# A change to a kernel

A Trainium2 kernel in raw Bass. Each change is traced through the code before it is run; then its result is given, and at the end why.

## The inputs

From the reference program:

~~~python
D_MODEL = 1024
BATCH = 1
SEQ = 1024
DEPTH = 1
N_MEM = 256
EPS = 1e-6
NEG_INF = -1e30
Q_BLOCK = 128
MLA_HEADS = 8
MLA_NOPE = 64
MLA_ROPE = 32
MLA_V = 64
MLA_Q_RANK = 256
MLA_KV_RANK = 128
ROPE_THETA = 10000.0
NSA_HEADS = 8
NSA_KV_GROUPS = 2
NSA_HD = 64
CMP_LEN = 32
CMP_STRIDE = 16
CMP_HIDDEN = 128
SLC_LEN = 64
SLC_TOPK = 16
WIN = 512
FORCE_SCORE = 1e9
REL_BUCKETS = 32
REL_MAX_EXACT = 16
REL_MAX_DIST = 512
MEM_HEADS = 4
MEM_HD = 64
N_EXPERTS = 32
TOP_K = 4
D_FF = 1024
SWIGLU_LIMIT = 7.0
SWIGLU_ALPHA = 1.702
MOE_BLOCK = 128
D_MIX = MLA_HEADS * MLA_V + NSA_HEADS * NSA_HD
IN_SPLIT_SIZES = (MLA_Q_RANK, MLA_KV_RANK, MLA_ROPE, NSA_HEADS * NSA_HD) + (NSA_KV_GROUPS * NSA_HD,) * 6 + (3 * NSA_HEADS,)
IN_COLS = sum(IN_SPLIT_SIZES)
kernel_name = "hymba_mla_nsa_t5bias_memxattn_gptoss_moe"
~~~

The reference program's inputs, by name, type and shape:

~~~text
x: float32 [1, 1024, 1024]
mem: float32 [1, 256, 1024]
g_attn_norm: float32 [1, 1024]
w_in: float32 [1, 1024, 1720]
g_cq: float32 [1, 256]
w_uq: float32 [1, 256, 768]
g_ckv: float32 [1, 128]
w_ukv: float32 [1, 128, 1024]
g_q_mla: float32 [1, 96]
g_k_mla: float32 [1, 96]
cmp_k_pos: float32 [1, 32, 64]
cmp_k_w1: float32 [1, 32, 64, 128]
cmp_k_w2: float32 [1, 128, 64]
cmp_v_pos: float32 [1, 32, 64]
cmp_v_w1: float32 [1, 32, 64, 128]
cmp_v_w2: float32 [1, 128, 64]
g_q_nsa: float32 [1, 64]
g_k_nsa: float32 [1, 64]
rel_table: float32 [32, 8]
g_out_mla: float32 [1, 512]
g_out_nsa: float32 [1, 512]
w_out: float32 [1, 1024, 1024]
g_mem_norm: float32 [1, 1024]
g_mem_src: float32 [1, 1024]
w_mq: float32 [1, 1024, 256]
w_mkv: float32 [1, 1024, 512]
g_mq: float32 [1, 64]
g_mk: float32 [1, 64]
w_mo: float32 [1, 256, 1024]
g_moe_norm: float32 [1, 1024]
router_w: float32 [1, 1024, 32]
router_b: float32 [1, 32]
w_gate_up: float32 [1, 32, 1024, 2048]
b_gate_up: float32 [1, 32, 2048]
w_down: float32 [1, 32, 1024, 1024]
b_down: float32 [1, 32, 1024]
~~~

## The kernel

This version passes the check below. Parts that the changes do not touch are left out, as marked.

~~~python
from contextlib import ExitStack
import numpy as np
import concourse.bass as bass
from concourse import mybir
F32 = mybir.dt.float32
U32 = mybir.dt.uint32
I32 = mybir.dt.int32
ALU = mybir.AluOpType
ACT = mybir.ActivationFunctionType
AX = mybir.AxisListType
P = 128
D = 1024
S = 1024
NT = S // P
KD = D // P
EPS = 1e-6
NEG = -1e30
HM, NOPE, ROPE, VD = 8, 64, 32, 64
QK = NOPE + ROPE
QR, KVR = 256, 128
HN, G, HD = 8, 2, 64
HPG = HN // G
CMP_LEN, CMP_STRIDE, CMP_HID = 32, 16, 128
NCMP = (S - CMP_LEN) // CMP_STRIDE + 1
WIN = 512
BUCKETS, MAX_EXACT, MAX_DIST = 32, 16, 512
N_MEM, MH, MHD = 256, 4, 64
NE, TOPK, FF = 32, 4, 1024
LIMIT, ALPHA = 7.0, 1.702
IN_COLS = 1720
PCH = 430
C_CQ, C_CKV, C_KR, C_Q = 0, 256, 384, 416
C_KC, C_VC, C_KS, C_VS, C_KW, C_VW, C_GT = 928, 1056, 1184, 1312, 1440, 1568, 1696
REV = S + P
PASS = 256
# ... lines 36 to 38 left out
CREDIT = 8
def give_credit(eng, sems):
    for s in sems:
        eng.sem_inc(s, CREDIT)
class Chain:
    def __init__(self, eng, sem, turn=0, per=0):
        self.eng, self.sem, self.base, self.per, self.n = eng, sem, turn * per, per, 0
    def __call__(self, ins):
        ins.then_inc(self.sem, 1)
        self.n += 1
        self.eng.wait_ge(self.sem, CREDIT + self.base + self.n)
    def end(self):
        assert self.n == self.per, (self.n, self.per)
def bcast(ap, shape):
    return ap.to_broadcast(shape)
def hold(eng, sem):
    eng.sem_inc(sem)
class Env:
    pass
def add_tools(nc, e, ctx):
    e.sb = lambda n, s, d=F32: ctx.enter_context(nc.sbuf_tensor(n, s, d))
    e.sems, e.plain_sems = [], []
    def sem(name):
        e.sems.append(nc.alloc_semaphore(name=name))
        return e.sems[-1]
    def dma_sem(name):
        e.plain_sems.append(nc.alloc_semaphore(name=name))
        return e.plain_sems[-1]
    def clear_all():
        nc.clear_and_free_semaphores(e.sems + e.plain_sems)
# ... lines 69 to 71 left out
    e.sem = sem
    e.ps = ctx.enter_context(nc.psum_tensor("ps" + str(nc.next_id()), [P, 8, 512], F32))
    return e.sb, e.sem, e.ps
def stage_setup(nc, e):
    with ExitStack() as ctx:
        sb, sem, ps = add_tools(nc, e, ctx)
# ... lines 78 to 83 left out
        ident = sb("ident_s", [P, P])
        s_in, s_tab, s_rows, s_rowsum = sem("u_in"), sem("u_table"), sem("u_rows"), sem("u_row_done")
        s_out = sem("u_rev_stored")
        with nc.Block() as block:
            @block.gpsimd
            def _(pool):
                give_credit(pool, e.sems)
            @block.sync
            def _(sp):
# ... lines 93 to 95 left out
                sp.dma_start(ident[:, :], e.c_ident).then_inc(s_in, 16)
# ... lines 97 to 103 left out
            def _(dve):
                dve.memset(table[:, :], 0.0).then_inc(s_tab, 1)
                dve.wait_ge(s_in, CREDIT + 16 * 6)
                for k, neg in enumerate((negrow, negwin)):
                    dve.wait_ge(s_rows, CREDIT + k + 1)
                    dve.tensor_tensor(rev[:, k, :].rearrange("h (c n) -> h c n", c=3), ps[0:HN + 1, 0:3, 0:REV // 3],
                                      neg[:, :].rearrange("h (c n) -> h c n", c=3), ALU.add).then_inc(s_rowsum, 1)
# ... lines 111 to 114 left out
            def _(pe):
# ... lines 116 to 123 left out
                for half in range(2):
                    for j in range(8):
                        n = half * 8 + j
                        mm = pe.transpose(ps[:, 4 + n // 4, (n % 4) * NE:(n % 4 + 1) * NE],
                                          bgu[:, 2 * P * j + half:2 * P * (j + 1):2], ident[0:NE, 0:NE])
                mm.then_inc(s_rows, 1)
def stage_project(nc, e):
    with ExitStack() as ctx:
        sb, sem, ps = add_tools(nc, e, ctx)
        def pair(name, shape):
            return [sb(name + str(b), shape) for b in range(2)]
        w_in = sb("w_in", [P, KD, IN_COLS])
        w_uq = sb("w_uq", [P, 2, HM * QK])
        w_ukv = sb("w_ukv", [P, HM * (NOPE + VD)])
        ident = sb("ident_a", [P, P])
        g_x = sb("g_x", [P, KD])
        g_c = sb("g_c", [P, 3])
        g_qk = sb("g_qk", [P, 2 * HM, QK])
        g_qn = sb("g_qn", [P, HD])
        g_kn = sb("g_kn", [P, HD])
        inv_d = sb("inv_d", [P, 14])
        post = sb("post", [P, 14])
        post2 = sb("post2", [P, 16])
        eps = sb("eps_a", [P, 1])
        x = pair("x_a", [P, D])
        trig = pair("trig", [P, ROPE])
        sq = sb("sq_a", [P, IN_COLS])
        st = pair("st_a", [P, 4])
        xn = pair("xn_a", [P, D])
        hT = pair("hT_a", [P, KD, P])
        pr = pair("pr", [P, IN_COLS])
        st1 = pair("st1", [P, 14])
        cn = pair("cn", [P, 384])
        cT = pair("cT", [P, 3, P])
        qk = pair("qk", [P, 2 * HM, QK])
        sqk = sq[:, 0:2 * HM * QK].rearrange("p (h d) -> p h d", d=QK)
        st2 = pair("st2", [P, 16])
        ra = pair("ra", [P, 4, 2 * HM, 16])
        v_m = pair("v_m", [P, HM, VD])
        nq = pair("nq", [P, 768])
# ... lines 164 to 189 stand in the diff
                for dst, src in ((ident[:, :], e.c_ident), (w_in[:, :, :], e.w_in[0].rearrange("(k p) n -> p k n", p=P)),
                                 (w_uq[:, :, :], e.w_uq[0].rearrange("(k p) n -> p k n", p=P)), (w_ukv[:, :], e.w_ukv[0]),
                                 (inv_d[:, :], e.c_inv_d.partition_broadcast(P)), (post[:, :], e.c_post.partition_broadcast(P)),
                                 (post2[:, :], e.c_post2.partition_broadcast(P)),
                                 (g_qn[:, :], e.g_q_nsa[0].partition_broadcast(P)), (g_kn[:, :], e.g_k_nsa[0].partition_broadcast(P))):
                    sp.dma_start(dst, src).then_inc(s_w, 16)
                    n += 1
                for i in range(2 * HM):
                    sp.dma_start(g_qk[:, i, :], (e.g_q_mla if i < HM else e.g_k_mla)[0].partition_broadcast(P)).then_inc(s_w, 16)
                    n += 1
                with nc.allow_non_contiguous_dma("gain columns, once"):
                    for dst, src in ((g_x[:, :], e.g_attn_norm[0].rearrange("(k p) -> p k", p=P)),
                                     (g_c[:, 0:2], e.g_cq[0].rearrange("(k p) -> p k", p=P)),
                                     (g_c[:, 2:3], e.g_ckv[0].rearrange("(k p) -> p k", p=P))):
                        sp.dma_start(dst, src).then_inc(s_w, 16)
# ... lines 205 to 412 stand in the diff
        ident = sb("ident_c", [P, P])
        kcT = sb("kcT_all", [HD, 2, G, S])
        w1 = sb("w1", [HD, 2, CMP_LEN, CMP_HID])
        w2 = sb("w2", [CMP_HID, 2, HD])
        pos = sb("pos", [CMP_LEN, 2, HD])
        posT = sb("posT", [HD, 2, CMP_LEN])
        pb = sb("pb", [CMP_HID, 2])
        gk = sb("gk", [P, HD])
        eps = sb("eps_c", [P, 1])
        u = sb("u", [CMP_HID, 2, G * NCMP])
        hid = sb("hid", [CMP_HID, 2, G * NCMP])
        cc = sb("cc", [NCMP, 2 * G, HD])
        sq = sb("sq_c", [NCMP, G, HD])
        st = sb("st_c", [NCMP, G])
        kT = sb("kT_c", [HD, G, NCMP])
        s_in, s_ps, s_dv, s_act, s_out = (sem("c_" + n) for n in ("in", "pe", "dve", "act", "stored"))
        with nc.Block() as block:
            @block.gpsimd
            def _(pool):
                give_credit(pool, e.sems)
            @block.sync
            def _(sp):
                sp.dma_start(ident[:, :], e.c_ident).then_inc(s_in, 16)
                sp.dma_start(gk[:, :], e.g_k_nsa[0].partition_broadcast(P)).then_inc(s_in, 16)
                for i in range(2):
                    for g in range(G):
                        sp.dma_start(kcT[:, i, g, :], e.d_cn[i, g * HD:(g + 1) * HD, :]).then_inc(s_in, 16)
                for i, (a, b, c) in enumerate(((e.cmp_k_w1, e.cmp_k_w2, e.cmp_k_pos), (e.cmp_v_w1, e.cmp_v_w2, e.cmp_v_pos))):
                    sp.dma_start(w1[:, i, :, :], a[0].rearrange("l d f -> d l f")).then_inc(s_in, 16)
                    sp.dma_start(w2[:, i, :], b[0]).then_inc(s_in, 16)
                    sp.dma_start(pos[:, i, :], c[0]).then_inc(s_in, 16)
                sp.wait_ge(s_dv, CREDIT + 11)
                sp.dma_start(e.d_ck.rearrange("g d n -> d g n"), kT[:, :, :]).then_inc(s_out, 16)
                sp.dma_start(e.d_cv.rearrange("g n d -> n g d"), cc[:, G:, :]).then_inc(s_out, 16)
                sp.wait_ge(s_out, CREDIT + 32)
            @block.tensor
            def _(pe):
                pe.wait_ge(s_in, CREDIT + 16 * 12)
                for i in range(2):
                    mm = pe.transpose(ps[0:HD, 0, i * CMP_LEN:(i + 1) * CMP_LEN], pos[:, i, :], ident[0:CMP_LEN, 0:CMP_LEN])
# ... lines 453 to 467 left out
                for g in range(G):
                    mm = pe.transpose(ps[0:HD, 6, g * P:g * P + NCMP], cc[:, g, :], ident[0:NCMP, 0:NCMP])
                mm.then_inc(s_ps, 1)
            @block.scalar
            def _(act):
# ... lines 473 to 476 left out
                act.activation(st[:, :], st[:, :], ACT.Sqrt, bias=eps[0:NCMP, 0:1], scale=1.0 / HD).then_inc(s_act, 1)
            @block.vector
            def _(dve):
                n = [0]
                def step(ins):
                    ins.then_inc(s_dv, 1)
                    n[0] += 1
                    dve.wait_ge(s_dv, CREDIT + n[0])
                step(dve.memset(eps[:, :], EPS))
# ... lines 486 to 488 left out
                for i in range(2):
                    step(dve.tensor_copy(pb[:, i:i + 1], ps[:, 3 + i, 0:1]))
                    step(dve.tensor_scalar(u[:, i, :], ps[:, 1 + i, 0:G * NCMP], pb[:, i:i + 1], None, ALU.add))
# ... lines 492 to 494 left out
                step(dve.tensor_tensor(sq[:, :, :], cc[:, 0:G, :], cc[:, 0:G, :], ALU.mult))
                step(dve.tensor_reduce(st[:, :], sq[:, :, :], AX.X, ALU.add))
                dve.wait_ge(s_act, CREDIT + 3)
                dve.reciprocal(st[:, :], st[:, :]).then_inc(s_act, 1)
                dve.wait_ge(s_act, CREDIT + 4)
                dve.tensor_tensor(cc[:, 0:G, :], cc[:, 0:G, :], bcast(st[:, :].unsqueeze(2), [NCMP, G, HD]), ALU.mult).then_inc(s_act, 1)
                dve.wait_ge(s_act, CREDIT + 5)
                step(dve.tensor_tensor(cc[:, 0:G, :], cc[:, 0:G, :], bcast(gk[0:NCMP, :].unsqueeze(1), [NCMP, G, HD]), ALU.mult))
                dve.wait_ge(s_ps, CREDIT + 4)
                step(dve.tensor_copy(kT[:, :, :], ps[0:HD, 6, 0:G * P].rearrange("p (g n) -> p g n", g=G)[:, :, 0:NCMP]))
def stage_attend(nc, e):
# ... lines 506 to 520 left out
    with ExitStack() as ctx:
        sb, sem, ps = add_tools(nc, e, ctx)
        plain = e.dma_sem
        ident = sb("ident_t", [P, P])
# ... lines 525 to 531 left out
        gates = sb("gates", [P, NT, HN, 3])
# ... lines 533 to 541 left out
        s_s, s_m, s_p, s_o, s_y, s_dch = (plain("t_" + n) for n in ("scores", "max", "probs", "out", "y", "dve_chain"))
        s_oT, s_back = plain("t_out_copied"), plain("t_out_rows")
# ... lines 544 to 562 left out
        with nc.Block() as block:
# ... lines 564 to 567 left out
            def _(sp):
                def load_mla(hp):
# ... lines 570 to 572 left out
                    sp.dma_start(qm[:, k, :, :], e.d_qm[2 * hp:2 * hp + 2].rearrange("h d n -> d h n")).then_inc(s_lm[k], 16)
                    sp.dma_start(km[:, k, :, :], e.d_km[2 * hp:2 * hp + 2].rearrange("h d n -> d h n")).then_inc(s_lm[k], 16)
                    for h in range(2):
                        sp.dma_start(vm[:, k, h, :, :], e.d_vm[2 * hp + h].rearrange("(t p) d -> p t d", p=P)).then_inc(s_lm[k], 16)
                def load_nsa(hp):
                    k, g = hp % 2, hp // 2
                    sp.dma_start(qn[:, k, :], e.d_qn_flat[2 * hp:2 * hp + 2].rearrange("h d n -> (h d) n")).then_inc(s_ln[k], 16)
                    for h in range(2):
                        half = slice(h * HD, (h + 1) * HD)
                        sp.dma_start(kn[half, k, :, :], e.d_kn[:, g * HD:(g + 1) * HD, :].rearrange("w d n -> d w n")).then_inc(s_ln[k], 16)
                        sp.dma_start(ck[half, k, :], e.d_ck[g]).then_inc(s_ln[k], 16)
                        sp.dma_start(strip[:, k, h, :], e.bias_rows(0, 2 * hp + h, 0, S)).then_inc(s_ln[k], 16)
                        sp.dma_start(wstrip[:, k, h, :], e.bias_rows(1, 2 * hp + h, S - WIN - P, WIN + P)).then_inc(s_ln[k], 16)
                        sp.dma_start(vn[:, k, h, :, :], e.d_vn[h][g].rearrange("(t p) d -> p t d", p=P)).then_inc(s_ln[k], 16)
# ... lines 587 to 614 left out
            def _(pe):
                def scores(u):
# ... lines 617 to 623 left out
                    for piece, c0, w in pieces(u):
                        if piece >= 2:
                            pe.wait_ge(s_m, 2 * (piece - 1))
                        for h in range(2):
                            half = slice(h * HD, (h + 1) * HD)
                            out = ps[:, 2 * (piece % 2) + h, 0:w]
                            cols = slice(lo + c0, lo + c0 + w)
                            rows = slice(q * P, (q + 1) * P)
# ... lines 632 to 694 left out
            def _(act):
                def copies(u, g):
                    for h in range(2):
                        if by_scalar(h, g) and g < TURNS[u + 1] - TURNS[u]:
                            dst, src = copy_probs(act, u, h, g)
                            act.activation(dst, src, ACT.Copy).then_inc(s_cp[h], 1)
                def exps(u):
                    k, n = u % DEPTH, parts(u)
                    w = width(*UNITS[u][1:])
                    for h in range(2):
                        act.wait_ge(s_m, 2 * (FIRST[u + 1] - 1) + h + 1)
                        act.activation(sc[:, k, h, 0:w], sc[:, k, h, 0:w], ACT.Exp, bias=nm[:, k, h, n - 1:n], scale=-1.0,
                                       accum_out=rs[:, k, h:h + 1]).then_inc(s_p, 1)
# ... lines 708 to 722 left out
            def _(dve):
# ... lines 724 to 744 left out
                def copies(u, g):
                    for h in range(2):
                        if not by_scalar(h, g) and g < TURNS[u + 1] - TURNS[u]:
                            dst, src = copy_probs(dve, u, h, g)
# ... lines 749 to 752 left out
                def finish(u):
                    hp, b, q = UNITS[u]
                    k = u % DEPTH
                    stored, y = (s_ym, ym) if b == "m" else (s_yn, yn)
# ... lines 757 to 787 left out
def stage_memory(nc, e):
    with ExitStack() as ctx:
        sb, sem, ps = add_tools(nc, e, ctx)
        MT = N_MEM // P
        ident = sb("ident_m", [P, P])
        w = sb("w_mkv", [P, KD, 2 * MH * MHD])
        gx, gk = sb("gx_m", [P, KD]), sb("gk_m", [P, MHD])
        eps = sb("eps_m", [P, 1])
        m, mn, sq = sb("m", [P, MT, D]), sb("mn", [P, D]), sb("sq_m", [P, D])
        st, sk = sb("st_m", [P, 2]), sb("sk_m", [P, MH])
# ... lines 798 to 873 left out
def stage_mix(nc, e):
    with ExitStack() as ctx:
        sb, sem, ps = add_tools(nc, e, ctx)
        NX = NT
        ident, before, ones = sb("ident_x", [P, P]), sb("before", [P, P]), sb("ones", [P, P])
# ... lines 879 to 883 left out
        eps = sb("eps_x", [P, 1])
# ... lines 885 to 891 left out
        pr, pT = sb("pr_x", [P, MH, N_MEM]), sb("pT_x", [P, 2 * MH, P])
# ... lines 893 to 899 left out
        s_y, s_x = [sem(f"x_y{i}") for i in range(2)], [sem(f"x_x{i}") for i in range(NX)]
# ... lines 901 to 1064 left out
                        dve.tensor_tensor(halves(x[:, a % NX, :]), ps[:, 2:4, :], halves(x[:, a % NX, :]), ALU.add).then_inc(m["x1"], 1)
# ... lines 1066 to 1094 left out
                        dve.tensor_tensor(halves(x[:, c % NX, :]), ps[:, 0:2, :], halves(x[:, c % NX, :]), ALU.add).then_inc(m["x2"], 1)
# ... lines 1096 to 1209 left out
        sb, sem, ps = add_tools(nc, e, ctx)
# ... lines 1211 to 1259 left out
def stage_experts(nc, e):
    with ExitStack() as ctx:
        sb, sem, ps = add_tools(nc, e, ctx)
        NCH = 4
        JD = FF // P
        ident = sb("ident_e", [P, P])
        wg = sb("wg", [P, NCH, KD, 512])
        wd = e.w_rows[:, :, :].rearrange("p (c k) n -> p c k n", k=2)
        src, dst = sb("src", [P, 2, 2], U32), sb("dst", [P, 2, 2], U32)
        xg, xT = sb("xg", [P, 2, D]), sb("xT_e", [P, KD, PASS])
        bias = sb("bias", [P, 16])
# ... lines 1271 to 1273 left out
        s_id, s_src, s_dst, s_xT, s_xTc, s_xset = (sem("e_" + n) for n in
            ("ident", "source_rows", "target_rows", "rowsT", "rowsT_copied", "rows_set"))
        s_x, s_st = e.dma_sem("e_rows"), e.dma_sem("e_stored")
        s_wg = [sem(f"e_wg{c}") for c in range(NCH)]
        s_wd = [sem(f"e_wd{c}") for c in range(NCH)]
        s_gu, s_g, s_up, s_sig, s_a, s_down, s_y, s_sd, s_dch = (sem("e_" + n) for n in
            ("gate_up", "gate", "up", "sigmoid", "act", "down", "y", "scatter_done", "dve_chain"))
# ... lines 1281 to 1509 left out
        e.d_qm, e.d_km, e.d_vm = d("d_qm", [HM, QK, S]), d("d_km", [HM, QK, S]), d("d_vm", [HM, S, VD])
        e.d_qn_flat = d("d_qn", [HN, HD, S])
        e.d_qn = [e.d_qn_flat[p::2] for p in range(2)]
        e.d_kn, e.d_cn = d("d_kn", [2, G * HD, S]), d("d_cn", [2, G * HD, S])
        e.d_vn = [d("d_vs", [G, S, HD]), d("d_vw", [G, S, HD])]
        e.d_gt = d("d_gt", [S, HN * 3])
# ... lines 1516 to 1540 left out
    half = ROPE // 2
# ... lines 1542 to 1570 left out
    e.x, e.mem, e.g_attn_norm, e.w_in, e.g_cq, e.w_uq = (dram[n] for n in 'x mem g_attn_norm w_in g_cq w_uq'.split())
    e.g_ckv, e.w_ukv, e.g_q_mla, e.g_k_mla, e.cmp_k_pos, e.cmp_k_w1 = (dram[n] for n in 'g_ckv w_ukv g_q_mla g_k_mla cmp_k_pos cmp_k_w1'.split())
# ... lines 1573 to 1577 left out
    e.c_ones, e.c_trig, e.c_inv_d, e.c_post, e.c_post2, e.c_cvalid = (dram[n] for n in 'c_ones c_trig c_inv_d c_post c_post2 c_cvalid'.split())
# ... lines 1579 to 1583 left out
~~~

## The check

Each version is built for the chip and then run in the instruction-level simulator with its race detector on. The run must end, and the outputs must be finite and agree with the reference within bounds. A version can fail by a data race, a semaphore race, a deadlock, NaN or inf, wrong values, a read of memory that it has not written, or a refusal by the build. The simulator fills memory that was never written with NaN and refuses most reads of bytes that still belong to an earlier tile.

## Change 1, to the kernel above

~~~diff
--- before.py
+++ after.py
@@ -164,26 +164,26 @@
         gt = pair("gt", [P, 24])
         qkT = pair("qkT", [QK, 2 * HM, P])
         nT = pair("nT", [P, 8, P])
-        s_w, s_ssq, s_std, s_xn, s_xT, s_hT = (sem("a_" + n) for n in ("weights", "ssq", "std", "xn", "xT", "hT"))
-        s_pr, s_prA, s_prD, s_st1, s_std1, s_cn, s_cT, s_cTd = (sem("a_" + n) for n in ("proj", "projA", "projD", "st1", "std1", "cn", "cT", "cTd"))
-        s_up, s_upA, s_upD, s_st2, s_std2, s_nq, s_qk, s_gt = (sem("a_" + n) for n in ("up", "upA", "upD", "st2", "std2", "nq", "qk", "gates"))
-        s_oT, s_oTA, s_oTD, s_st, s_dch, s_ach = (sem("a_" + n) for n in ("outT", "outTA", "outTD", "stored", "dve_chain", "act_chain"))
-        s_qkg, s_ra, s_ro, s_eps = sem("a_qkg"), sem("a_ra"), sem("a_ro"), sem("a_eps")
-        s_x, s_trig = e.dma_sem("a_x"), e.dma_sem("a_trig")
-        DVE_A = 17
+        s_w = e.dma_sem("a_weights")
+        names = lambda *ns: (e.dma_sem("a_" + n) for n in ns)
+        s_eps, s_ssq, s_std, s_xn, s_xT, s_hT = names("eps", "ssq", "std", "xn", "xT", "hT")
+        s_pr, s_prA, s_prD, s_st1, s_std1, s_cn, s_cT, s_cTd = names("proj", "projA", "projD", "st1", "std1", "cn", "cT", "cTd")
+        s_up, s_upA, s_upD, s_st2, s_std2, s_nq, s_gt = names("up", "upA", "upD", "st2", "std2", "nq", "gates")
+        s_n, s_q, s_nT, s_qA, s_qD, s_qkg, s_ra, s_ro, s_qk = names("turned_n", "turned_q", "nT", "qkTA", "qkTD", "qkg", "ra", "ro", "qk")
+        s_dch = e.dma_sem("a_dve_chain")
+        s_st = [e.dma_sem(f"a_stored{b}") for b in range(2)]
+        s_x, s_trig = ([e.dma_sem(f"a_{n}{b}") for b in range(2)] for n in ("x", "trig"))
         with nc.Block() as block:
             @block.gpsimd
             def _(pool):
-                give_credit(pool, e.sems)
-                with pool.Fori(0, NT // 2) as u:
-                    pool.wait_ge(s_xn, CREDIT + 2 * u)
-                    hold(pool, e.pool_passed)
-                    for b in range(2):
-                        pool.dma_start(x[b][:, :], e.x[0, bass.ds((2 * u + b) * P, P), :]).then_inc(s_x, 16)
-                    pool.wait_ge(s_qk, CREDIT + 2 * u)
-                    hold(pool, e.pool_passed)
-                    for b in range(2):
-                        pool.dma_start(trig[b][:, :], e.c_trig[bass.ds((2 * u + b) * P, P), :]).then_inc(s_trig, 16)
+                for t in range(0, NT):
+                    b, rows = t % 2, slice(t * P, (t + 1) * P)
+                    if t >= 2:
+                        pool.wait_ge(s_xn, t - 1)
+                    pool.dma_start(x[b][:, :], e.x[0, rows, :]).then_inc(s_x[b], 16)
+                    if t >= 2:
+                        pool.wait_ge(s_qk, t - 1)
+                    pool.dma_start(trig[b][:, :], e.c_trig[rows, :]).then_inc(s_trig[b], 16)
             @block.sync
             def _(sp):
                 n = 0
@@ -205,208 +205,230 @@
                         n += 1
                 assert n == 28
                 sp.dma_start(e.d_bias.rearrange("h p n -> p h n"), bass.AP(e.d_rev.tensor, 0, [[0, P], [REV, 2 * (HN + 1)], [1, REV]])).then_inc(e.rev_copied, 16)
-                with sp.Fori(0, NT // 2) as u:
-                    for b in range(2):
-                        t = 2 * u + b
-                        rows = bass.ds(t * P, P)
-                        sp.wait_ge(s_upD, CREDIT + t + 1)
-                        sp.dma_start(e.d_vm[:, rows, :].rearrange("h p d -> p h d"), v_m[b][:, :, :]).then_inc(s_st, 16)
-                        sp.wait_ge(s_gt, CREDIT + t + 1)
-                        sp.dma_start(e.d_gt[rows, :], gt[b][:, :]).then_inc(s_st, 16)
-                        for i, c in enumerate((C_VS, C_VW)):
-                            sp.dma_start(e.d_vn[i][:, rows, :].rearrange("g p d -> p g d"),
-                                         pr[b][:, c:c + 128].rearrange("p (g d) -> p g d", d=HD)).then_inc(s_st, 16)
-                    for b in range(2):
-                        t = 2 * u + b
-                        rows = bass.ds(t * P, P)
-                        sp.wait_ge(s_oTA, CREDIT + t + 1)
-                        sp.wait_ge(s_oTD, CREDIT + t + 1)
-                        hold(sp, e.sp_passed)
-                        sp.dma_start(e.d_qm[:, :, rows].rearrange("h d p -> d h p"), qkT[b][:, 0:HM, :]).then_inc(s_st, 16)
-                        sp.dma_start(e.d_km[:, :, rows].rearrange("h d p -> d h p"), qkT[b][:, HM:, :]).then_inc(s_st, 16)
-                        for par in range(2):
-                            sp.dma_start(e.d_qn[par][:, :, rows].rearrange("j d p -> d j p"), nT[b][HD * par:HD * (par + 1), 0:4, :]).then_inc(s_st, 16)
-                        sp.dma_start(e.d_kn[:, :, rows].rearrange("w d p -> d w p"), nT[b][:, 4:6, :]).then_inc(s_st, 16)
-                        sp.dma_start(e.d_cn[:, :, rows].rearrange("w d p -> d w p"), nT[b][:, 6:8, :]).then_inc(s_st, 16)
-                sp.wait_ge(s_st, CREDIT + 160 * NT)
+                for t in range(NT):
+                    b, rows = t % 2, slice(t * P, (t + 1) * P)
+                    sp.wait_ge(s_prA, t + 1)
+                    sp.wait_ge(s_prD, t + 1)
+                    for i, c in enumerate((C_VS, C_VW)):
+                        sp.dma_start(e.d_vn[i][:, rows, :].rearrange("g p d -> p g d"),
+                                     pr[b][:, c:c + 128].rearrange("p (g d) -> p g d", d=HD)).then_inc(s_st[b], 16)
+                    sp.wait_ge(s_upD, t + 1)
+                    sp.dma_start(e.d_vm[:, rows, :].rearrange("h p d -> p h d"), v_m[b][:, :, :]).then_inc(s_st[b], 16)
+                    sp.wait_ge(s_gt, t + 1)
+                    sp.dma_start(e.d_gt[rows, :], gt[b][:, :]).then_inc(s_st[b], 16)
+                    sp.wait_ge(s_nT, t + 1)
+                    for par in range(2):
+                        sp.dma_start(e.d_qn[par][:, :, rows].rearrange("j d p -> d j p"), nT[b][HD * par:HD * (par + 1), 0:4, :]).then_inc(s_st[b], 16)
+                    sp.dma_start(e.d_kn[:, :, rows].rearrange("w d p -> d w p"), nT[b][:, 4:6, :]).then_inc(s_st[b], 16)
+                    sp.dma_start(e.d_cn[:, :, rows].rearrange("w d p -> d w p"), nT[b][:, 6:8, :]).then_inc(s_st[b], 16)
+                    sp.wait_ge(s_qA, t + 1)
+                    sp.wait_ge(s_qD, t + 1)
+                    sp.dma_start(e.d_qm[:, :, rows].rearrange("h d p -> d h p"), qkT[b][:, 0:HM, :]).then_inc(s_st[b], 16)
+                    sp.dma_start(e.d_km[:, :, rows].rearrange("h d p -> d h p"), qkT[b][:, HM:, :]).then_inc(s_st[b], 16)
+                for b in range(2):
+                    sp.wait_ge(s_st[b], 160 * (NT // 2))
             @block.scalar
             def _(act):
-                act.wait_ge(s_w, CREDIT + 16 * 28)
-                act.wait_ge(s_eps, CREDIT + 1)
-                with act.Fori(0, NT // 2) as u:
-                    ch = Chain(act, s_ach, u, 2)
-                    act.wait_ge(s_x, 32 * u + 32)
-                    hold(act, e.act_passed)
-                    for b in range(2):
-                        t = 2 * u + b
-                        act.wait_ge(s_std1, CREDIT + t - 1)
-                        act.activation(xn[b][:, :], x[b][:, :], ACT.Square, accum_out=st[b][:, 0:1]).then_inc(s_ssq, 1)
-                        act.wait_ge(s_ssq, CREDIT + t + 1)
-                        act.activation(st[b][:, 1:2], st[b][:, 0:1], ACT.Sqrt, bias=eps[:, 0:1], scale=1.0 / D).then_inc(s_std, 1)
-                    for b in range(2):
-                        t = 2 * u + b
-                        act.wait_ge(s_pr, CREDIT + t + 1)
-                        act.wait_ge(s_st, CREDIT + 320 * u)
-                        act.activation(pr[b][:, 0:2 * PCH].rearrange("p (c n) -> p c n", c=2), ps[:, 4 * b:4 * b + 2, 0:PCH], ACT.Copy).then_inc(s_prA, 1)
-                    for b in range(2):
-                        t = 2 * u + b
-                        act.wait_ge(s_st1, CREDIT + t + 1)
-                        act.activation(st1[b][:, :], st1[b][:, :], ACT.Sqrt, bias=eps[:, 0:1]).then_inc(s_std1, 1)
-                    for b in range(2):
-                        t = 2 * u + b
-                        act.wait_ge(s_up, CREDIT + t + 1)
-                        act.activation(qk[b][:, 0:HM, :].rearrange("p (c n) d -> p c (n d)", c=2), ps[:, 4 * b:4 * b + 2, 0:4 * QK], ACT.Copy).then_inc(s_upA, 1)
-                        act.wait_ge(s_prD, CREDIT + t + 1)
-                        ch(act.activation(gt[b][:, :], pr[b][:, C_GT:C_GT + 24], ACT.Sigmoid))
-                    for b in range(2):
-                        t = 2 * u + b
-                        act.wait_ge(s_st2, CREDIT + t + 1)
-                        act.activation(st2[b][:, :], st2[b][:, :], ACT.Sqrt, bias=eps[:, 0:1], scale=1.0 / QK).then_inc(s_std2, 1)
-                    for b in range(2):
-                        t = 2 * u + b
-                        act.wait_ge(s_oT, CREDIT + 4 * u + 1 + b)
-                        act.activation(nT[b][:, :, :].rearrange("p (c n) d -> p c (n d)", c=2), ps[:, 4 * b:4 * b + 2, :], ACT.Copy).then_inc(s_gt, 1)
-                    for b in range(2):
-                        t = 2 * u + b
-                        act.wait_ge(s_oT, CREDIT + 4 * u + 3 + b)
-                        act.activation(qkT[b][:, 0:HM, :].rearrange("p (c n) d -> p c (n d)", c=2), ps[0:QK, 4 * b:4 * b + 2, :], ACT.Copy).then_inc(s_oTA, 1)
-                    ch.end()
+                def spread(t):
+                    b = t % 2
+                    act.wait_ge(s_x[b], 16 * (t // 2) + 16)
+                    if t >= 2:
+                        act.wait_ge(s_xT, t - 1)
+                    act.activation(xn[b][:, :], x[b][:, :], ACT.Square, accum_out=st[b][:, 0:1]).then_inc(s_ssq, 1)
+                    act.wait_ge(s_ssq, t + 1)
+                    act.activation(st[b][:, 1:2], st[b][:, 0:1], ACT.Sqrt, bias=eps[:, 0:1], scale=1.0 / D).then_inc(s_std, 1)
+                def rest(t):
+                    b = t % 2
+                    act.wait_ge(s_st1, t + 1)
+                    act.activation(st1[b][:, :], st1[b][:, :], ACT.Sqrt, bias=eps[:, 0:1]).then_inc(s_std1, 1)
+                    act.wait_ge(s_up, t + 1)
+                    act.activation(qk[b][:, 0:HM, :].rearrange("p (c n) d -> p c (n d)", c=2), ps[:, 4 * b:4 * b + 2, 0:4 * QK], ACT.Copy).then_inc(s_upA, 1)
+                    act.wait_ge(s_st2, t + 1)
+                    act.activation(st2[b][:, :], st2[b][:, :], ACT.Sqrt, bias=eps[:, 0:1], scale=1.0 / QK).then_inc(s_std2, 1)
+                    act.wait_ge(s_prD, t + 1)
+                    act.activation(gt[b][:, :], pr[b][:, C_GT:C_GT + 24], ACT.Sigmoid).then_inc(s_gt, 1)
+                    act.wait_ge(s_n, t + 1)
+                    act.activation(nT[b][:, :, :].rearrange("p (c n) d -> p c (n d)", c=2), ps[:, 4 * b:4 * b + 2, :], ACT.Copy).then_inc(s_nT, 1)
+                    act.wait_ge(s_q, t + 1)
+                    act.activation(qkT[b][:, 0:HM, :].rearrange("p (c n) d -> p c (n d)", c=2), ps[0:QK, 4 * b:4 * b + 2, :], ACT.Copy).then_inc(s_qA, 1)
+                act.wait_ge(s_w, 16 * 28)
+                act.wait_ge(s_eps, 1)
+                spread(0)
+                spread(1)
+                for t in range(NT):
+                    b = t % 2
+                    act.wait_ge(s_pr, t + 1)
+                    if t >= 2:
+                        act.wait_ge(s_st[b], 160 * (t // 2))
+                    act.activation(pr[b][:, 0:2 * PCH].rearrange("p (c n) -> p c n", c=2), ps[:, 4 * b:4 * b + 2, 0:PCH], ACT.Copy).then_inc(s_prA, 1)
+                    if t + 2 < NT:
+                        spread(t + 2)
+                    rest(t)
             @block.vector
             def _(dve):
+                n = [0]
+                def ch(ins):
+                    ins.then_inc(s_dch, 1)
+                    n[0] += 1
+                    dve.wait_ge(s_dch, n[0])
+                def rows_of(t):
+                    b = t % 2
+                    dve.wait_ge(s_std, t + 1)
+                    ch(dve.reciprocal(st[b][:, 2:3], st[b][:, 1:2]))
+                    dve.tensor_scalar(xn[b][:, :], x[b][:, :], st[b][:, 2:3], None, ALU.mult).then_inc(s_xn, 1)
+                def columns_of(t):
+                    b = t % 2
+                    for c in range(2):
+                        dve.wait_ge(s_xT, t + 1)
+                        dve.tensor_tensor(hT[b][:, 4 * c:4 * c + 4, :], ps[:, 4 * b + c, :].rearrange("p (n d) -> p n d", d=P),
+                                          bcast(g_x[:, 4 * c:4 * c + 4].unsqueeze(2), [P, 4, P]), ALU.mult).then_inc(s_hT, 1)
+                def spreads(t):
+                    b = t % 2
+                    dve.wait_ge(s_pr, t + 1)
+                    if t >= 2:
+                        dve.wait_ge(s_st[b], 160 * (t // 2))
+                    dve.tensor_copy(pr[b][:, 2 * PCH:].rearrange("p (c n) -> p c n", c=2), ps[:, 4 * b + 2:4 * b + 4, 0:PCH]).then_inc(s_prD, 1)
+                    dve.wait_ge(s_prD, t + 1)
+                    dve.wait_ge(s_prA, t + 1)
+                    ch(dve.tensor_tensor(sq[:, :], pr[b][:, :], pr[b][:, :], ALU.mult))
+                    ch(dve.tensor_reduce(st1[b][:, 0:1], sq[:, C_CQ:C_CQ + QR], AX.X, ALU.add))
+                    ch(dve.tensor_reduce(st1[b][:, 1:2], sq[:, C_CKV:C_CKV + KVR], AX.X, ALU.add))
+                    ch(dve.tensor_reduce(st1[b][:, 2:10], sq[:, C_Q:C_Q + 512].rearrange("p (h d) -> p h d", d=HD), AX.X, ALU.add))
+                    ch(dve.tensor_reduce(st1[b][:, 10:12], sq[:, C_KS:C_KS + 128].rearrange("p (h d) -> p h d", d=HD), AX.X, ALU.add))
+                    ch(dve.tensor_reduce(st1[b][:, 12:14], sq[:, C_KW:C_KW + 128].rearrange("p (h d) -> p h d", d=HD), AX.X, ALU.add))
+                    dve.tensor_tensor(st1[b][:, :], st1[b][:, :], inv_d[:, :], ALU.mult).then_inc(s_st1, 1)
+                def rest(t):
+                    b = t % 2
+                    dve.wait_ge(s_std1, t + 1)
+                    ch(dve.reciprocal(st1[b][:, :], st1[b][:, :]))
+                    ch(dve.tensor_tensor(st1[b][:, :], st1[b][:, :], post[:, :], ALU.mult))
+                    ch(dve.tensor_scalar(cn[b][:, 0:QR], pr[b][:, C_CQ:C_CQ + QR], st1[b][:, 0:1], None, ALU.mult))
+                    dve.tensor_scalar(cn[b][:, QR:], pr[b][:, C_CKV:C_CKV + KVR], st1[b][:, 1:2], None, ALU.mult).then_inc(s_cn, 1)
+                    dve.wait_ge(s_cT, t + 1)
+                    dve.tensor_tensor(cT[b][:, :, :], ps[:, 4 * b + 3, 0:384].rearrange("p (n d) -> p n d", d=P),
+                                      bcast(g_c[:, :].unsqueeze(2), [P, 3, P]), ALU.mult).then_inc(s_cTd, 1)
+                    for dst, src, r, m in ((0, C_Q, 2, 8), (512, C_KS, 10, 2), (640, C_KW, 12, 2)):
+                        d3 = nq[b][:, dst:dst + m * HD].rearrange("p (h d) -> p h d", d=HD)
+                        dve.tensor_tensor(d3, pr[b][:, src:src + m * HD].rearrange("p (h d) -> p h d", d=HD),
+                                          bcast(st1[b][:, r:r + m].unsqueeze(2), [P, m, HD]), ALU.mult).then_inc(s_nq, 1)
+                    dve.wait_ge(s_nq, 4 * t + 3)
+                    ch(dve.tensor_tensor(nq[b][:, 0:512].rearrange("p (h d) -> p h d", d=HD), nq[b][:, 0:512].rearrange("p (h d) -> p h d", d=HD),
+                                         bcast(g_qn[:, :].unsqueeze(1), [P, 8, HD]), ALU.mult))
+                    dve.tensor_tensor(nq[b][:, 512:].rearrange("p (h d) -> p h d", d=HD), nq[b][:, 512:].rearrange("p (h d) -> p h d", d=HD),
+                                      bcast(g_kn[:, :].unsqueeze(1), [P, 4, HD]), ALU.mult).then_inc(s_nq, 1)
+                    dve.wait_ge(s_up, t + 1)
+                    kv = ps[:, 4 * b + 2:4 * b + 4, :].rearrange("p c (n d) -> p c n d", d=NOPE + VD)
+                    ch(dve.tensor_copy(qk[b][:, HM:, 0:NOPE].rearrange("p (c n) d -> p c n d", c=2), kv[:, :, :, 0:NOPE]))
+                    dve.tensor_copy(v_m[b][:, :, :].rearrange("p (c n) d -> p c n d", c=2), kv[:, :, :, NOPE:]).then_inc(s_upD, 1)
+                    ch(dve.tensor_copy(qk[b][:, HM:, NOPE:], bcast(pr[b][:, C_KR:C_KR + ROPE].unsqueeze(1), [P, HM, ROPE])))
+                    dve.wait_ge(s_upA, t + 1)
+                    ch(dve.tensor_tensor(sqk, qk[b][:, :, :], qk[b][:, :, :], ALU.mult))
+                    dve.tensor_reduce(st2[b][:, :], sqk, AX.X, ALU.add).then_inc(s_st2, 1)
+                    dve.wait_ge(s_std2, t + 1)
+                    ch(dve.reciprocal(st2[b][:, :], st2[b][:, :]))
+                    ch(dve.tensor_tensor(st2[b][:, :], st2[b][:, :], post2[:, :], ALU.mult))
+                    ch(dve.tensor_tensor(qk[b][:, :, :], qk[b][:, :, :], bcast(st2[b][:, :].unsqueeze(2), [P, 16, QK]), ALU.mult))
+                    dve.tensor_tensor(qk[b][:, :, :], qk[b][:, :, :], g_qk[:, :, :], ALU.mult).then_inc(s_qkg, 1)
+                    dve.wait_ge(s_qkg, t + 1)
+                    dve.wait_ge(s_trig[b], 16 * (t // 2) + 16)
+                    x1, x2 = qk[b][:, :, NOPE:NOPE + 16], qk[b][:, :, NOPE + 16:]
+                    cos, sin = (bcast(trig[b][:, a:a + 16].unsqueeze(1), [P, 16, 16]) for a in (0, 16))
+                    for m, (half, factor) in enumerate(((x1, cos), (x2, sin), (x2, cos), (x1, sin))):
+                        dve.tensor_tensor(ra[b][:, m, :, :], half, factor, ALU.mult).then_inc(s_ra, 1)
+                    dve.wait_ge(s_ra, 4 * t + 4)
+                    dve.tensor_tensor(x1, ra[b][:, 0, :, :], ra[b][:, 1, :, :], ALU.subtract).then_inc(s_ro, 1)
+                    dve.tensor_tensor(x2, ra[b][:, 2, :, :], ra[b][:, 3, :, :], ALU.add).then_inc(s_qk, 1)
+                    dve.wait_ge(s_q, t + 1)
+                    dve.tensor_copy(qkT[b][:, HM:, :].rearrange("p (c n) d -> p c (n d)", c=2), ps[0:QK, 4 * b + 2:4 * b + 4, :]).then_inc(s_qD, 1)
                 dve.memset(eps[:, :], EPS).then_inc(s_eps, 1)
-                dve.wait_ge(s_w, CREDIT + 16 * 28)
-                with dve.Fori(0, NT // 2) as u:
-                    ch = Chain(dve, s_dch, u, 2 * DVE_A)
-                    for b in range(2):
-                        t = 2 * u + b
-                        dve.wait_ge(s_std, CREDIT + t + 1)
-                        ch(dve.reciprocal(st[b][:, 2:3], st[b][:, 1:2]))
-                        dve.tensor_scalar(xn[b][:, :], x[b][:, :], st[b][:, 2:3], None, ALU.mult).then_inc(s_xn, 1)
-                    for b in range(2):
-                        t = 2 * u + b
-                        dve.wait_ge(s_xT, CREDIT + t + 1)
-                        dve.wait_ge(s_pr, CREDIT + t - 1)
-                        dve.tensor_tensor(hT[b][:, :, :].rearrange("p (c n) d -> p c n d", c=2), ps[:, 4 * b:4 * b + 2, :].rearrange("p c (n d) -> p c n d", d=P),
-                                          bcast(g_x[:, :].rearrange("p (c n) -> p c n", c=2).unsqueeze(3), [P, 2, 4, P]), ALU.mult).then_inc(s_hT, 1)
-                    for b in range(2):
-                        t = 2 * u + b
-                        dve.wait_ge(s_pr, CREDIT + t + 1)
-                        dve.wait_ge(s_st, CREDIT + 320 * u)
-                        dve.tensor_copy(pr[b][:, 2 * PCH:].rearrange("p (c n) -> p c n", c=2), ps[:, 4 * b + 2:4 * b + 4, 0:PCH]).then_inc(s_prD, 1)
-                        dve.wait_ge(s_prD, CREDIT + t + 1)
-                        dve.wait_ge(s_prA, CREDIT + t + 1)
-                        ch(dve.tensor_tensor(sq[:, :], pr[b][:, :], pr[b][:, :], ALU.mult))
-                        ch(dve.tensor_reduce(st1[b][:, 0:1], sq[:, C_CQ:C_CQ + QR], AX.X, ALU.add))
-                        ch(dve.tensor_reduce(st1[b][:, 1:2], sq[:, C_CKV:C_CKV + KVR], AX.X, ALU.add))
-                        ch(dve.tensor_reduce(st1[b][:, 2:10], sq[:, C_Q:C_Q + 512].rearrange("p (h d) -> p h d", d=HD), AX.X, ALU.add))
-                        ch(dve.tensor_reduce(st1[b][:, 10:12], sq[:, C_KS:C_KS + 128].rearrange("p (h d) -> p h d", d=HD), AX.X, ALU.add))
-                        ch(dve.tensor_reduce(st1[b][:, 12:14], sq[:, C_KW:C_KW + 128].rearrange("p (h d) -> p h d", d=HD), AX.X, ALU.add))
-                        dve.tensor_tensor(st1[b][:, :], st1[b][:, :], inv_d[:, :], ALU.mult).then_inc(s_st1, 1)
-                    for b in range(2):
-                        t = 2 * u + b
-                        dve.wait_ge(s_std1, CREDIT + t + 1)
-                        ch(dve.reciprocal(st1[b][:, :], st1[b][:, :]))
-                        ch(dve.tensor_tensor(st1[b][:, :], st1[b][:, :], post[:, :], ALU.mult))
-                        ch(dve.tensor_scalar(cn[b][:, 0:QR], pr[b][:, C_CQ:C_CQ + QR], st1[b][:, 0:1], None, ALU.mult))
-                        dve.tensor_scalar(cn[b][:, QR:], pr[b][:, C_CKV:C_CKV + KVR], st1[b][:, 1:2], None, ALU.mult).then_inc(s_cn, 1)
-                    for b in range(2):
-                        t = 2 * u + b
-                        dve.wait_ge(s_cT, CREDIT + t + 1)
-                        dve.tensor_tensor(cT[b][:, :, :], ps[:, 4 * b + 3, 0:384].rearrange("p (n d) -> p n d", d=P),
-                                          bcast(g_c[:, :].unsqueeze(2), [P, 3, P]), ALU.mult).then_inc(s_cTd, 1)
-                        for dst, src, r, n in ((0, C_Q, 2, 8), (512, C_KS, 10, 2), (640, C_KW, 12, 2)):
-                            d3 = nq[b][:, dst:dst + n * HD].rearrange("p (h d) -> p h d", d=HD)
-                            dve.tensor_tensor(d3, pr[b][:, src:src + n * HD].rearrange("p (h d) -> p h d", d=HD),
-                                              bcast(st1[b][:, r:r + n].unsqueeze(2), [P, n, HD]), ALU.mult).then_inc(s_nq, 1)
-                        dve.wait_ge(s_nq, CREDIT + 4 * t + 3)
-                        ch(dve.tensor_tensor(nq[b][:, 0:512].rearrange("p (h d) -> p h d", d=HD), nq[b][:, 0:512].rearrange("p (h d) -> p h d", d=HD),
-                                             bcast(g_qn[:, :].unsqueeze(1), [P, 8, HD]), ALU.mult))
-                        dve.tensor_tensor(nq[b][:, 512:].rearrange("p (h d) -> p h d", d=HD), nq[b][:, 512:].rearrange("p (h d) -> p h d", d=HD),
-                                          bcast(g_kn[:, :].unsqueeze(1), [P, 4, HD]), ALU.mult).then_inc(s_nq, 1)
-                    for b in range(2):
-                        t = 2 * u + b
-                        dve.wait_ge(s_up, CREDIT + t + 1)
-                        kv = ps[:, 4 * b + 2:4 * b + 4, :].rearrange("p c (n d) -> p c n d", d=NOPE + VD)
-                        ch(dve.tensor_copy(qk[b][:, HM:, 0:NOPE].rearrange("p (c n) d -> p c n d", c=2), kv[:, :, :, 0:NOPE]))
-                        dve.tensor_copy(v_m[b][:, :, :].rearrange("p (c n) d -> p c n d", c=2), kv[:, :, :, NOPE:]).then_inc(s_upD, 1)
-                        ch(dve.tensor_copy(qk[b][:, HM:, NOPE:], bcast(pr[b][:, C_KR:C_KR + ROPE].unsqueeze(1), [P, HM, ROPE])))
-                        dve.wait_ge(s_upA, CREDIT + t + 1)
-                        ch(dve.tensor_tensor(sqk, qk[b][:, :, :], qk[b][:, :, :], ALU.mult))
-                        dve.tensor_reduce(st2[b][:, :], sqk, AX.X, ALU.add).then_inc(s_st2, 1)
-                    for b in range(2):
-                        t = 2 * u + b
-                        dve.wait_ge(s_std2, CREDIT + t + 1)
-                        ch(dve.reciprocal(st2[b][:, :], st2[b][:, :]))
-                        ch(dve.tensor_tensor(st2[b][:, :], st2[b][:, :], post2[:, :], ALU.mult))
-                        ch(dve.tensor_tensor(qk[b][:, :, :], qk[b][:, :, :], bcast(st2[b][:, :].unsqueeze(2), [P, 16, QK]), ALU.mult))
-                        dve.tensor_tensor(qk[b][:, :, :], qk[b][:, :, :], g_qk[:, :, :], ALU.mult).then_inc(s_qkg, 1)
-                        dve.wait_ge(s_qkg, CREDIT + t + 1)
-                        dve.wait_ge(s_trig, 32 * u + 32)
-                        hold(dve, e.dve_passed)
-                        x1, x2 = qk[b][:, :, NOPE:NOPE + 16], qk[b][:, :, NOPE + 16:]
-                        cos, sin = (bcast(trig[b][:, a:a + 16].unsqueeze(1), [P, 16, 16]) for a in (0, 16))
-                        for n, (half, factor) in enumerate(((x1, cos), (x2, sin), (x2, cos), (x1, sin))):
-                            dve.tensor_tensor(ra[b][:, n, :, :], half, factor, ALU.mult).then_inc(s_ra, 1)
-                        dve.wait_ge(s_ra, CREDIT + 4 * t + 4)
-                        dve.tensor_tensor(x1, ra[b][:, 0, :, :], ra[b][:, 1, :, :], ALU.subtract).then_inc(s_ro, 1)
-                        dve.tensor_tensor(x2, ra[b][:, 2, :, :], ra[b][:, 3, :, :], ALU.add).then_inc(s_qk, 1)
-                    for b in range(2):
-                        t = 2 * u + b
-                        dve.wait_ge(s_oT, CREDIT + 4 * u + 3 + b)
-                        dve.tensor_copy(qkT[b][:, HM:, :].rearrange("p (c n) d -> p c (n d)", c=2), ps[0:QK, 4 * b + 2:4 * b + 4, :]).then_inc(s_oTD, 1)
-                        dve.wait_ge(s_oTD, CREDIT + t + 1)
-                    ch.end()
+                dve.wait_ge(s_w, 16 * 28)
+                rows_of(0)
+                rows_of(1)
+                columns_of(0)
+                for t in range(NT):
+                    if t + 1 < NT:
+                        columns_of(t + 1)
+                    spreads(t)
+                    if t + 2 < NT:
+                        rows_of(t + 2)
+                    rest(t)
             @block.tensor
             def _(pe):
-                pe.wait_ge(s_w, CREDIT + 16 * 28)
-                with pe.Fori(0, NT // 2) as u:
-                    for b in range(2):
-                        t = 2 * u + b
-                        pe.wait_ge(s_xn, CREDIT + t + 1)
-                        pe.wait_ge(s_oTA, CREDIT + t - 1)
-                        pe.wait_ge(s_oTD, CREDIT + t - 1)
-                        for k in range(KD):
-                            mm = pe.transpose(ps[:, 4 * b + k // 4, (k % 4) * P:(k % 4 + 1) * P], xn[b][:, k * P:(k + 1) * P], ident[:, :])
-                        mm.then_inc(s_xT, 1)
-                    for b in range(2):
-                        t = 2 * u + b
-                        pe.wait_ge(s_hT, CREDIT + t + 1)
-                        for c in range(4):
-                            for k in range(KD):
-                                mm = pe.matmul(ps[:, 4 * b + c, 0:PCH], hT[b][:, k, :], w_in[:, k, c * PCH:(c + 1) * PCH], start=(k == 0), stop=(k == KD - 1))
+                def turn_x(t):
+                    b = t % 2
+                    pe.wait_ge(s_xn, t + 1)
+                    if t >= 2:
+                        pe.wait_ge(s_qA, t - 1)
+                        pe.wait_ge(s_qD, t - 1)
+                    for k in range(KD):
+                        mm = pe.transpose(ps[:, 4 * b + k // 4, (k % 4) * P:(k % 4 + 1) * P], xn[b][:, k * P:(k + 1) * P], ident[:, :])
+                    mm.then_inc(s_xT, 1)
+                def into(t, c, ks):
+                    b = t % 2
+                    for k in ks:
+                        if c == 0 and k % 4 == 0:
+                            pe.wait_ge(s_hT, 2 * t + k // 4 + 1)
+                        mm = pe.matmul(ps[:, 4 * b + c, 0:PCH], hT[b][:, k, :], w_in[:, k, c * PCH:(c + 1) * PCH], start=(k == 0), stop=(k == KD - 1))
+                    if c == 3 and ks[-1] == KD - 1:
                         mm.then_inc(s_pr, 1)
-                    for b in range(2):
-                        t = 2 * u + b
-                        pe.wait_ge(s_cn, CREDIT + t + 1)
-                        pe.wait_ge(s_prD, CREDIT + t + 1)
-                        for k in range(3):
-                            mm = pe.transpose(ps[:, 4 * b + 3, k * P:(k + 1) * P], cn[b][:, k * P:(k + 1) * P], ident[:, :])
-                        mm.then_inc(s_cT, 1)
-                    for b in range(2):
-                        t = 2 * u + b
-                        pe.wait_ge(s_cTd, CREDIT + t + 1)
-                        pe.wait_ge(s_prA, CREDIT + t + 1)
-                        for c in range(2):
-                            for k in range(2):
-                                pe.matmul(ps[:, 4 * b + c, 0:4 * QK], cT[b][:, k, :], w_uq[:, k, c * 4 * QK:(c + 1) * 4 * QK], start=(k == 0), stop=(k == 1))
-                        for c in range(2):
-                            mm = pe.matmul(ps[:, 4 * b + 2 + c, :], cT[b][:, 2, :], w_ukv[:, c * 512:(c + 1) * 512], start=True, stop=True)
-                        mm.then_inc(s_up, 1)
-                    for b in range(2):
-                        t = 2 * u + b
-                        pe.wait_ge(s_nq, CREDIT + 4 * t + 4)
-                        pe.wait_ge(s_upA, CREDIT + t + 1)
-                        for j in range(8):
-                            src = nq[b][:, j * P:(j + 1) * P] if j < 6 else pr[b][:, C_KC + (j - 6) * P:C_KC + (j - 5) * P]
-                            mm = pe.transpose(ps[:, 4 * b + j // 4, (j % 4) * P:(j % 4 + 1) * P], src, ident[:, :])
-                        mm.then_inc(s_oT, 1)
-                    for b in range(2):
-                        t = 2 * u + b
-                        pe.wait_ge(s_qk, CREDIT + t + 1)
-                        pe.wait_ge(s_gt, CREDIT + t + 1)
-                        for j in range(2 * HM):
-                            mm = pe.transpose(ps[0:QK, 4 * b + j // 4, (j % 4) * P:(j % 4 + 1) * P], qk[b][:, j, :], ident[:, :])
-                        mm.then_inc(s_oT, 1)
+                def turn_c(t):
+                    b = t % 2
+                    pe.wait_ge(s_cn, t + 1)
+                    pe.wait_ge(s_prD, t + 1)
+                    for k in range(3):
+                        mm = pe.transpose(ps[:, 4 * b + 3, k * P:(k + 1) * P], cn[b][:, k * P:(k + 1) * P], ident[:, :])
+                    mm.then_inc(s_cT, 1)
+                def up(t):
+                    b = t % 2
+                    pe.wait_ge(s_cTd, t + 1)
+                    pe.wait_ge(s_prA, t + 1)
+                    for c in range(2):
+                        for k in range(2):
+                            pe.matmul(ps[:, 4 * b + c, 0:4 * QK], cT[b][:, k, :], w_uq[:, k, c * 4 * QK:(c + 1) * 4 * QK], start=(k == 0), stop=(k == 1))
+                    for c in range(2):
+                        mm = pe.matmul(ps[:, 4 * b + 2 + c, :], cT[b][:, 2, :], w_ukv[:, c * 512:(c + 1) * 512], start=True, stop=True)
+                    mm.then_inc(s_up, 1)
+                def turn_n(t):
+                    b = t % 2
+                    pe.wait_ge(s_nq, 4 * t + 4)
+                    pe.wait_ge(s_upA, t + 1)
+                    for j in range(8):
+                        src = nq[b][:, j * P:(j + 1) * P] if j < 6 else pr[b][:, C_KC + (j - 6) * P:C_KC + (j - 5) * P]
+                        mm = pe.transpose(ps[:, 4 * b + j // 4, (j % 4) * P:(j % 4 + 1) * P], src, ident[:, :])
+                    mm.then_inc(s_n, 1)
+                def turn_q(t):
+                    b = t % 2
+                    pe.wait_ge(s_qk, t + 1)
+                    pe.wait_ge(s_nT, t + 1)
+                    for j in range(2 * HM):
+                        mm = pe.transpose(ps[0:QK, 4 * b + j // 4, (j % 4) * P:(j % 4 + 1) * P], qk[b][:, j, :], ident[:, :])
+                    mm.then_inc(s_q, 1)
+                pe.wait_ge(s_w, 16 * 28)
+                turn_x(0)
+                for c in range(4):
+                    into(0, c, range(KD))
+                turn_x(1)
+                for t in range(NT):
+                    more = t + 1 < NT
+                    if more:
+                        into(t + 1, 0, range(KD))
+                        into(t + 1, 1, range(4))
+                    turn_c(t)
+                    if more:
+                        into(t + 1, 1, range(4, 6))
+                    up(t)
+                    if more:
+                        into(t + 1, 1, range(6, KD))
+                        into(t + 1, 2, range(4))
+                    turn_n(t)
+                    if more:
+                        into(t + 1, 2, range(4, KD))
+                        into(t + 1, 3, range(4))
+                    turn_q(t)
+                    if more:
+                        into(t + 1, 3, range(4, KD))
+                    if t + 2 < NT:
+                        turn_x(t + 2)
 def stage_compress(nc, e):
     with ExitStack() as ctx:
         sb, sem, ps = add_tools(nc, e, ctx)
~~~

### Trace

**1. Hunks in order.**
- Semaphores: all stage semaphores now come from `e.dma_sem` (no credit). `s_oT*` splits into `s_n`, `s_q`, `s_nT`, `s_qA`, `s_qD`. `s_st`, `s_x`, `s_trig` become one per parity.
- gpsimd: `give_credit`, `Fori` and `hold` go; loads of `x[b]` and `trig[b]` become a static loop.
- sync: ten stores per tile in a new order on `s_st[b]`.
- scalar: `spread`, the `pr` copy, and `rest`, with tile t+2's square moved ahead of `rest(t)`.
- vector: `rows_of`, `columns_of` (now two halves), `spreads`, `rest`; the chain counter is a Python list.
- tensor: projection matmuls of t+1 (banks 4b'..4b'+3) are placed between tile t's stages (banks 4b..4b+3).

**2. Names and credit.** The `names` calls unpack 6, 8, 7 and 9 values for 6, 8, 7 and 9 targets. The total is 1+6+8+7+9+1+2+4 = 38 semaphores against 34 before. No stage wait still adds CREDIT, and nothing in the new text draws from `sem`, so no credit is owed. `s_w`: 9+16+3 = 28 loads, 448, equal to `16 * 28`. In vector `rest` the loop variables are now `m`, so they do not shadow the list `n`. The definition of `e.dma_sem` and any wait on the `passed` semaphores stand in omitted lines.

**3. Loads.** x(2) waits `s_xn >= 1`, which is `rows_of(0)`, the last reader of `x[0]`; the Square read it earlier, by way of `s_std`. x(7) waits 6, which is `rows_of(5)`. trig(2) waits `s_qk >= 1`, behind `s_ra >= 4` of tile 0. Can another load meet `s_x[b] >= 16*(t//2)+16`? x(t+2) goes out only after `s_xn >= t+1`, which follows the ACT wait for x(t). The same holds for `s_trig[b]` through `s_qk`, so each semaphore has one load in flight.

**4. `xn` and `st`.** `spread(2)` overwrites `xn[0]` with the square and waits `s_xT >= 1`, so `turn_x(0)` has read it. `st[0][:,1:2]` was read by the reciprocal before `s_xn` = 1, and `s_xT` = 1 comes after that. `rows_of(2)` then waits `s_std >= 3`. The order Square, Sqrt, reciprocal, scale has a semaphore at each link (`s_ssq`, `s_std`, `s_dch`).

**5. `hT`, where `dve.wait_ge(s_pr, t - 1)` was removed.** Does `columns_of(2)` overwrite `hT[0]` while `into(0, ...)` reads it? It is called in vector trip 1, after `spreads(0)` waited `s_pr >= 1`, raised by the last matmul of `into(0,3)`. At trip 6, `columns_of(7)` follows `spreads(5)`, which waited `s_pr >= 6`. Covered.

**6. Split `s_hT` counts.** Tile t raises it to 2t+1 and 2t+2. `into(t,0)` at k=0 waits 2t+1: bank 4b has been read and `hT` blocks 0..3 written, so bank 4b may be overwritten while DVE reads 4b+1. At k=4 it waits 2t+2, before anything in c=1 writes bank 4b+1. For t=7 these are 15 and 16, and the DVE total is 16. The operands are [P,4,128] on all three sides.

**7. Accumulation groups.** For tile t+1 the pieces are c=0: 0..7; c=1: 0..3, 4..5, 6..7; c=2: 0..3, 4..7; c=3: 0..3, 4..7. Each k occurs once, with start at 0 and stop at 7. Does a transpose or `up(t)` between them clear the bits of an open group? The Trainium skill's PSUM page says a starting matmul clears only the bank its output is in; those outputs lie in 4b..4b+3 and the open group in 4b'. `s_pr` is raised only for c=3 with last k=7: once for t=0 by `range(KD)`, once for each other tile by `range(4, KD)`.

**8. PSUM reuse inside tile t.** `turn_c` writes 4b+3 after `s_prD`. `up` writes all four: 4b, 4b+1 after `s_prA`, 4b+3 after `s_cTd`, and 4b+2 is covered by `s_prD` in `turn_c`. `turn_n` writes 4b, 4b+1 after `s_upA`. `turn_q` waits `s_nT` for those two. What about 4b+2, 4b+3, which DVE reads into `v_m` with only `s_upD`? The x2 add that raises `s_qk` is later on DVE. VectorE's queue is strict FIFO in the skill, and the next instruction, the KR copy, is followed by a wait on its own completion before further work. That read is over when `s_qk` rises.

**9. PSUM reuse across tiles.** `turn_x(t+2)` waits `s_qA >= t+1` and `s_qD >= t+1`, tile t's last reads of its four banks. `into(t+2, 2..3)` is later on PE, so it inherits this. Tiles 0 and 1 have no earlier user.

**10. `pr` and the stores.** Per tile: 2 `d_vn`, `d_vm`, `d_gt`, 2 `d_qn`, `d_kn`, `d_cn`, `d_qm`, `d_km` make 10, or 160. Both writers of `pr[b]` wait `160*(t//2)`: 160 at t=2, 480 at t=7. Can tile t's own stores fill that count early? The first needs `s_prA` and `s_prD` at t+1, both raised after those waits. The full count also covers `v_m`, `gt`, `nT`, `qkT`. The final waits are 640 for four tiles of each parity. VS and VW start at 1312 and 1568, in the half copied by DVE; SP waits `s_prD`. Gates at 1696 lie in the same half, and ACT waits `s_prD`.

**11. Remaining buffers.** `cn[b]` was read by `turn_c(t-2)`, for which DVE waited `s_cT`. `cT[b]` was read by `up(t-2)`, behind `s_up`. `nq[b]` was read by `turn_n(t-2)`, earlier on PE than `turn_q(t-2)`, whose `s_q` DVE waited for. `qk[b]` needs `s_q >= t-1`, waited on ACT and DVE in `rest(t-2)`. The shared `sq` and its alias `sqk` are used by DVE alone: each write is chained before its reduces, and between the last reduce and the next square lie waits on ACT and PE that depend on `s_st2`. `s_nq` reaches 4t+3 before the gain products, 4t+4 after.

**12. Deadlock, trip 0.** DVE `columns_of(1)` needs `turn_x(1)`, issued after `into(0,*)`. `spreads(0)` needs `s_pr` = 1 and `s_prA` = 1, both reachable. ACT `spread(2)` needs x(2), hence `s_xn >= 1`, and `s_xT >= 1`. `rows_of(2)` follows. ACT `rest(0)` and DVE `rest(0)` alternate: std1, cn, cT, cTd, up, upA, st2, std2, qk, q. PE meets `into(1,*)` between, whose only outside need is `s_hT` 3 and 4, already produced. ACT takes std2 before gt and nT, and `turn_q` needs both qk and nT, so no cycle forms.

**13. Trips 3 and 7.** ACT `spread(5)` needs x(5); gpsimd must first pass trig(4), which waits `s_qk >= 3`, from DVE `rest(2)`, earlier than trip 3. PE `into(4,0)` needs `columns_of(4)`, which needs `turn_x(4)`, which needs `s_qD >= 3` from `rest(2)`. At trip 7 no `into`, `spread` or `rows_of` is issued, and every wait has its eighth increment.

**14. Weighing.** No fault appears. The riskiest new access is the overwrite of `hT[b]` and of banks 4b'..4b'+3 by the next tile's work. It is closed by `dve.wait_ge(s_pr, t + 1)` in the preceding `spreads`, and by the `s_qA`/`s_qD` waits in `turn_x`. What remains uncertain is the omitted code around semaphore clearing and the dropped `hold` calls. The forecast is a pass.

Verdict before the run: it passes the check (chance of passing: 87 in 100).

### Result

The version passed the check. It also gave the right result on a Trainium2 chip.

## Why change 1 passed

A near version failed with a semaphore race:

~~~text
SemaphoreRace: Activation (I-509) waits for semaphore $136 a_x >= 16, which can be met by Pool (I-307) (incremented it to 16) and also by Pool (I-309) (incremented it to 32): on hardware the wait may pass after either.
~~~

From that version to this one:

~~~diff
--- before.py
+++ after.py
@@ -173,5 +173,5 @@
         s_dch = e.dma_sem("a_dve_chain")
         s_st = [e.dma_sem(f"a_stored{b}") for b in range(2)]
-        s_x, s_trig = e.dma_sem("a_x"), e.dma_sem("a_trig")
+        s_x, s_trig = ([e.dma_sem(f"a_{n}{b}") for b in range(2)] for n in ("x", "trig"))
         with nc.Block() as block:
             @block.gpsimd
@@ -181,8 +181,8 @@
                     if t >= 2:
                         pool.wait_ge(s_xn, t - 1)
-                    pool.dma_start(x[b][:, :], e.x[0, rows, :]).then_inc(s_x, 16)
+                    pool.dma_start(x[b][:, :], e.x[0, rows, :]).then_inc(s_x[b], 16)
                     if t >= 2:
                         pool.wait_ge(s_qk, t - 1)
-                    pool.dma_start(trig[b][:, :], e.c_trig[rows, :]).then_inc(s_trig, 16)
+                    pool.dma_start(trig[b][:, :], e.c_trig[rows, :]).then_inc(s_trig[b], 16)
             @block.sync
             def _(sp):
@@ -232,5 +232,5 @@
                 def spread(t):
                     b = t % 2
-                    act.wait_ge(s_x, 16 * t + 16)
+                    act.wait_ge(s_x[b], 16 * (t // 2) + 16)
                     if t >= 2:
                         act.wait_ge(s_xT, t - 1)
@@ -331,5 +331,5 @@
                     dve.tensor_tensor(qk[b][:, :, :], qk[b][:, :, :], g_qk[:, :, :], ALU.mult).then_inc(s_qkg, 1)
                     dve.wait_ge(s_qkg, t + 1)
-                    dve.wait_ge(s_trig, 16 * t + 16)
+                    dve.wait_ge(s_trig[b], 16 * (t // 2) + 16)
                     x1, x2 = qk[b][:, :, NOPE:NOPE + 16], qk[b][:, :, NOPE + 16:]
                     cos, sin = (bcast(trig[b][:, a:a + 16].unsqueeze(1), [P, 16, 16]) for a in (0, 16))
~~~

The easiest place to break is the load semaphore. The code before the change let both loads of a pair share one semaphore, and `act.wait_ge(s_x, 32 * u + 32)` waited for both. The new loop waits per tile, and x(0) and x(1) are issued with no wait between them.

In the near version both raise `s_x` by 16, and `act.wait_ge(s_x, 16 * t + 16)` asks for 16 at t=0. The message names this: Activation I-509 can be met by Pool I-307 (to 16) or I-309 (to 32). Only the first two loads on `s_x`, x(0) and x(1), raise it to 16 and 32. The Trainium skill's DMA page adds that two DMAs in flight on one semaphore mix their partial increments, so 16 need not mean that x(0) has landed.

Here `.then_inc(s_x[b], 16)` and `act.wait_ge(s_x[b], 16 * (t // 2) + 16)` split by parity. The next load on `s_x[0]`, x(2), waits `pool.wait_ge(s_xn, t - 1)`, which is 1. `rows_of(0)` raises that only after `s_std` = 1, hence after ACT's wait for x(0). `s_trig[b]` is held the same way by `s_qk`. The message does not name trig, and a race on it in the near version is shown by no run.

The trace in hindsight. The forecast was right. Step 3 decided it: it asked whether another load could meet the wait and closed that with `s_xn` and `s_qk`.

Step 1, "`s_oT*` splits into `s_n`, `s_q`, `s_nT`": false for `s_nT`, whose `nT` copy formerly raised `s_gt`.

Step 13, "every wait has its eighth increment": false. At t=7 `s_nq` and `s_ra` are awaited at 32, `s_trig[1]` at 64 after four loads, `s_st[1]` at 480.

Step 8 infers completion from FIFO order. `s_ro`, which nothing awaits, rests on the same inference for x1 before `turn_q`, and the trace omits it. The check and the chip run raised nothing there.

Step 2 says that the definition of `e.dma_sem` stands in omitted lines. That is false of its body: `def dma_sem(name)` is printed, as is `clear_all` up to its clear of `e.sems + e.plain_sems`; the lines that attach them are left out.

Step 2 left the waits on the `passed` semaphores open, and step 14 semaphore clearing and the dropped `hold` calls; the pass shows no fault from them.

To carry over. When a paired loop that waits for both DMA loads becomes a per-tile pipeline, check for each semaphore that the next load on it cannot be issued until the consumer has passed its wait for the previous one, or until the previous one has completed.
